# A change to a kernel

A Trainium2 kernel in Tile. Each change is traced through the code before it is run; then its result is given, and at the end why.

## The inputs

From the reference program:

~~~python
D_MODEL = 1024
BATCH = 1
SEQ = 1024
DEPTH = 2
DEC_BATCH = 8
DEC_SEQ = 1
PAST_LEN = 8192
PAGE_SIZE = 128
N_MIXERS = 2
N_RET_LAYERS = (DEPTH + 1) // 2
N_MLP_LAYERS = DEPTH // 2
RET_HEADS = 4
RET_DK = D_MODEL // RET_HEADS
RET_DV = 2 * RET_DK
RET_QKW = RET_HEADS * RET_DK
RET_VW = RET_HEADS * RET_DV
RET_CHUNK = 128
ROPE_BASE = 10000.0
MLP_WIDTH = 2 * D_MODEL
MLP_GROUPS = 8
MLP_GW = MLP_WIDTH // MLP_GROUPS
MLP_CHUNK = 128
ALPHA = (2 * DEPTH) ** 0.25
BETA = (8 * DEPTH) ** -0.25
LN_EPS = 1e-5
kernel_name = 'retnet_gmlp_interleaved_step'
_first_inputs = setup_inputs
_narrow_inputs = setup_inputs
~~~

The reference program's inputs, by name, type and shape:

~~~text
x_prompt: float32 [1, 1024, 1024]
x_sample: float32 [8, 1, 1024]
state_ret: float32 [1, 8, 4, 256, 512]
ln_gain: float32 [2, 1024]
ln_bias: float32 [2, 1024]
w_in_ret: float32 [1, 1024, 6144]
gn_gain_ret: float32 [1, 2048]
w_out_ret: float32 [1, 2048, 1024]
w_in_mlp: float32 [1, 1024, 6144]
ln_gain_mlp: float32 [1, 2048]
ln_bias_mlp: float32 [1, 2048]
w_spatial: float32 [1, 8, 128, 128]
b_spatial: float32 [1, 8, 128]
w_out_mlp: float32 [1, 2048, 1024]
~~~

## The kernel

This version passes the check below. Parts that the changes do not touch are left out, as marked.

~~~python
import math
from contextlib import ExitStack
import numpy as np
import concourse.bass as bass
import concourse.tile as tile
from concourse import mybir
from concourse._compat import with_exitstack
from concourse.masks import make_identity
F32 = mybir.dt.float32
F32R = mybir.dt.float32r
AF = mybir.ActivationFunctionType
ALU = mybir.AluOpType
PSUM = bass.MemoryType.PSUM
DRAM = bass.MemoryType.DRAM
D = 1024
SEQ = 1024
NB = 8
T = SEQ + NB
H = 4
DV = 512
KT = 8
TB = SEQ // 128
CH = 256
NCH = SEQ // CH
GR = 8
MW = 2048
PAST = 8192
ALPHA = 4.0 ** 0.25
EPS = 1e-5
CW = 344
HT = T // 2
NSLOT = 48
GAMMA = [1.0 - 2.0 ** (-5.0 - h) for h in range(H)]
@with_exitstack
def retnet_gmlp_step(ctx: ExitStack, tc: tile.TileContext, a, o):
    nc = tc.nc
    act, dve, pool, pe, sp = nc.scalar, nc.vector, nc.gpsimd, nc.tensor, nc.sync
    ctx.enter_context(tc.manual_schedule())
    const = ctx.enter_context(tc.tile_pool(name="const", bufs=1))
    big = ctx.enter_context(tc.tile_pool(name="big", bufs=NSLOT))
    small = ctx.enter_context(tc.tile_pool(name="small", bufs=2))
    psp = ctx.enter_context(tc.tile_pool(name="psp", bufs=8, space=PSUM))
    dram = ctx.enter_context(tc.tile_pool(name="dram", bufs=1, space=DRAM))
    def S(name, shape=(128, T), dt=F32):
        return big.tile(list(shape), dt, tag="s", name=name)
    def PS(name):
        return psp.tile([128, 512], F32, tag="ps", name=name)
    def f(ap):
        return ap.bitcast(F32)
    def mm(out, lhs, rhs, start, stop, skip=False):
        pe.matmul(out, lhs, rhs, start=start, stop=stop, skip_group_check=skip)
    def mm3(out, lh, ll, rh, rl, start, stop, skip=False):
        mm(out, lh, rh, start, False, skip)
        mm(out, lh, rl, False, False, skip)
        mm(out, ll, rh, False, stop, skip)
    ident = const.tile([128, 128], F32, name="ident")
    make_identity(nc, ident)
    warm = psp.tile([128, 512], F32, tag="ps", name="warm")
    for _ in range(8):
        pe.transpose(warm[:, :128], ident, ident)
    mhalf = const.tile([128, 8], F32, name="mhalf")
    pool.memset(mhalf, -0.5)
    gneg = const.tile([128, 2 * H], F32, name="gneg")
    epsg = const.tile([128, 2 * H], F32, name="epsg")
    gng = const.tile([128, 16], F32, name="gng")
    bsp = const.tile([128, GR], F32, name="bsp")
    w00 = const.tile([NB, GR], F32, name="w00")
    b00 = const.tile([NB, GR], F32, name="b00")
    xd = const.tile([128, KT, 16], F32R, name="xd")
    yd = const.tile([128, 16, 16], F32R, name="yd")
    gd = const.tile([128, 16, NB], F32, name="gd")
    ydT = const.tile([128, 16, NB], F32, name="ydT")
    qd_dec = const.tile([128, H, 2, NB], F32, name="qd_dec")
    kd_dec = const.tile([128, H, 2, NB], F32, name="kd_dec")
    onehot = const.tile([128, NB * NB], F32R, name="onehot")
    pool.memset(f(onehot), 0.0)
    pool.memset(f(onehot)[:, 0:NB * NB:NB + 1], 1.0)
    mdT = const.tile([128, 16, NB], F32, name="mdT")
    vst = const.tile([128, TB, GR, 6], F32, name="vst")
    vmv = const.tile([128, TB, 2], F32, name="vmv")
    vrs = const.tile([128, TB], F32, name="vrs")
    qk_s = [dram.tile([128, 4, SEQ], F32, name=f"qk_s{h}") for h in range(H)]
    v_s = [dram.tile([128, TB, DV], F32, name=f"v_s{h}") for h in range(H)]
    g_s = [dram.tile([128, 4, SEQ], F32, name=f"g_s{h}") for h in range(H)]
    vd_s = [dram.tile([NB, DV], F32, name=f"vd_s{h}") for h in range(H)]
    x1_s = dram.tile([TB, 128, D], F32, name="x1_s")
    x1d_s = dram.tile([NB, D], F32, name="x1d_s")
    gv_s = [dram.tile([128, TB, 256], F32, name=f"gv_s{g}") for g in range(GR)]
    y_s = [dram.tile([128, 4, SEQ], F32, name=f"y_s{q}") for q in range(4)]
    raw, W = {}, {}
    NP = a["w"].shape[0]
    def wload(p):
        if p >= NP:
            return
        for half in range(2):
            wload_half(p, half)
    def wload_half(p, half):
        t = S(f"wr{p}_{half}", (128, 1024))
        sp.dma_start(t, a["w"][p, half])
        raw.setdefault(p, []).append(t)
    def wsplit(p, part, eng=dve):
        if p >= NP:
            return
        half, lo = divmod(part, 2)
        src = raw[p][half]
        if lo == 0:
            t = S(f"wh{p}_{half}", (128, 1024), F32R)
            act.copy(t, src)
            W.setdefault(p, []).append([t])
        else:
            t = S(f"wl{p}_{half}", (128, 1024), F32R)
            eng.tensor_tensor(t, src, f(W[p][half][0]), ALU.subtract)
            W[p][half].append(t)
    HOLD_LOAD, HOLD_SPLIT = (24, 25, 31, 32, 33, 63), (24, 31, 32, 63)
    PAIRS = (2, 6, 10, 14)
    later = []
    def run_later():
        todo, later[:] = later[:], []
        for fn in todo:
            fn()
# ... lines 121 to 145 left out
    def wk(p, kt, n_kt_half, cols):
        half, k = divmod(kt, n_kt_half)
        hh, ll = W[p][half]
        return hh[:, k * cols:(k + 1) * cols], ll[:, k * cols:(k + 1) * cols]
    def fm_piece(p, xh, xl, evac, kt_outer=False, per_group=None):
        def one(ps, kt, blk, c):
            wh, wl = wk(p, kt, 4, 256)
            wh, wl = wh[:, blk * 128:blk * 128 + 128], wl[:, blk * 128:blk * 128 + 128]
            sl = slice(c * CW, (c + 1) * CW)
            mm3(ps[:, :CW], wh, wl, xh[kt][:, sl], xl[kt][:, sl], kt == 0, kt == KT - 1)
# ... lines 156 to 165 left out
        for c in range(3):
# ... lines 167 to 175 left out
            evac(c, pss[0], pss[1])
    def tm_piece(p, xh, xl, xdec, evac, evac_dec, hook=None):
        n = 512 if p in PAIRS else 256
        def wt(kt):
            return wk(p + kt // 4, kt % 4, 2, 512) if p in PAIRS else wk(p, kt, 4, 256)
# ... lines 181 to 190 left out
        ps = PS(f"tmd{p}")
# ... lines 192 to 196 left out
    def dec_fold(ps, n, name, then):
        t16 = small.tile([16, 512], F32, tag="t16", bufs=1, name=f"t16{name}")
        t8 = small.tile([NB, 512], F32, tag="t8", bufs=1, name=f"t8{name}")
        r8 = small.tile([NB, 512], F32, tag="r8", name=f"r8{name}")
        act.copy(t16[:, :n], ps[:16, :n])
        act.dma_start(t8[:, :n], t16[8:16, :n])
        def add():
            dve.tensor_tensor(r8[:, :n], t16[:8, :n], t8[:, :n], ALU.add)
            then(r8)
        later.append(add)
    def rstd_of(var, eps, np_, n, name):
        t = small.tile([128, 8], F32, tag="rs_t", name=f"rst{name}")
        r = small.tile([128, 8], F32, tag="rs_r", name=f"rsr{name}")
        if isinstance(eps, float):
            dve.tensor_scalar(t[:np_, :n], var, eps, None, ALU.add)
        else:
            dve.tensor_tensor(t[:np_, :n], var, eps, ALU.add)
        pool.tensor_tensor(r[:np_, :n], t[:np_, :n], mhalf[:np_, :n], ALU.pow)
        return r
# ... lines 216 to 218 left out
    def cuts(n, k):
        return [slice(i * (n // k), (i + 1) * (n // k)) for i in range(k)]
# ... lines 221 to 223 left out
    def xload(kt, k=1):
        xr[kt] = S(f"xr{kt}")
        for cs in cuts(T, k):
            sp.dma_start(xr[kt][:, cs], a["xT"][kt][:, cs])
    def w0load(kt):
        cs = slice(kt * 256, (kt + 1) * 256)
        sp.dma_start(w0[:, cs], a["w"][0, 0][:, cs])
    def w0split(kt):
        cs = slice(kt * 256, (kt + 1) * 256)
        act.copy(w0h[:, cs], w0[:, cs])
        dve.tensor_tensor(w0l[:, cs], w0[:, cs], f(w0h[:, cs]), ALU.subtract)
# ... lines 235 to 248 left out
        eng = dve if kt % 2 == 0 or kt == 1 else pool
# ... lines 250 to 269 left out
    def rotary(p, h, is_k):
        st = {}
        def evac(c, p1, p2):
            if c == 0:
                st["o"] = (S(f"ro{p}_0"), S(f"ro{p}_1"))
# ... lines 275 to 285 left out
            def dec():
                for b, t in enumerate((o1, o2)):
                    sp.dma_start(qk_s[h][:, 2 * is_k + b, :], t[:, :SEQ])
                    td = t[:, SEQ:T]
                    if is_k:
                        pool.tensor_scalar(kd_dec[:, h, b, :], td, 1.0 / 16.0, None, ALU.mult)
                    else:
                        pool.tensor_copy(qd_dec[:, h, b, :], td)
            later.append(lambda: later.append(dec))
        return evac
    def v_evac(p, h):
        st = {}
        def evac(i, ps):
            if i % 2 == 0:
                st["t"] = S(f"v{p}_{i}", (128, 2, DV))
            t = st["t"]
            act.activation(t[:, i % 2, :], ps, AF.Copy, scale=gneg[:, 2 * h + i % 2:2 * h + i % 2 + 1])
            if i % 2 == 1:
                sp.dma_start(v_s[h][:, i - 1:i + 1, :], t)
        def dec(ps):
            dec_fold(ps, DV, f"v{p}", lambda r: sp.dma_start(vd_s[h], r))
        return evac, dec
    def g_evac(p, h, part):
        st = {}
        def evac(c, p1, p2):
            if c == 0:
                st["t"] = (S(f"g{p}_0"), S(f"g{p}_1"))
            sl = slice(c * CW, (c + 1) * CW)
            for b, ps in enumerate((p1, p2)):
                t = st["t"][b]
                act.activation(t[:, sl], ps[:, :CW], AF.Silu)
                if c == 2:
                    sp.dma_start(g_s[h][:, 2 * part + b, :], t[:, :SEQ])
                    act.copy(gd[:, 4 * h + 2 * part + b, :], t[:, SEQ:T])
        return evac
    dec_ps, vbc, U = {}, {}, {}
    NU = H * NB
    def dec_load(n):
        if n >= NU:
            return
        h, b = divmod(n, NB)
        if b % 2 == 0:
            vbc[n // 2] = S(f"vbc{n}", (128, 2, DV))
            sp.dma_start(vbc[n // 2], vd_s[h][b:b + 2, :].partition_broadcast(128))
        U[n] = {"s": S(f"s0_{n}", (128, 2, DV))}
        sp.dma_start(U[n]["s"], a["state"][b, h].rearrange("(d p) e -> p d e", p=128))
    def dec_update(n):
        if n >= NU:
            return
        h, b = divmod(n, NB)
        s = U[n]["s"]
        t = S(f"dt{n}", (128, 2, DV))
        vb = vbc[n // 2][:, b % 2, :]
        for d in range(2):
            act.activation(t[:, d, :], vb, AF.Copy, scale=kd_dec[:, h, d, b:b + 1])
        dve.scalar_tensor_tensor(s, s, GAMMA[h], t, ALU.mult, ALU.add)
        sp.dma_start(o["rs"][b, h].rearrange("(d p) e -> p d e", p=128), s)
    def dec_contract(n):
        if not 0 <= n < NU:
            return
        h, b = divmod(n, NB)
        s = U[n].pop("s")
        w = U[n]["w"] = S(f"dw{n}", (128, 2, DV))
        act.activation(w[:, 1, :], s[:, 1, :], AF.Copy, scale=qd_dec[:, h, 1, b:b + 1])
        dve.scalar_tensor_tensor(w[:, 0, :], s[:, 0, :], qd_dec[:, h, 0, b:b + 1], w[:, 1, :], ALU.mult, ALU.add)
    def dec_split(n):
        if not 0 <= n < NU:
            return
        w = U[n].pop("w")[:, 0, :]
        hl = U[n]["hl"] = S(f"dhl{n}", (128, 2, DV), F32R)
        act.copy(hl[:, 0, :], w)
        pool.tensor_tensor(hl[:, 1, :], w, f(hl[:, 0, :]), ALU.subtract)
    def dec_mm(n):
        if not 0 <= n < NU:
            return
        h, b = divmod(n, NB)
        hl = U.pop(n)["hl"]
        if b == 0:
            dec_ps[h] = PS(f"dps{h}")
        z = onehot[:, b * NB:(b + 1) * NB]
        mm(dec_ps[h][:NB, :], z, hl[:, 0, :], b == 0, False)
        mm(dec_ps[h][:NB, :], z, hl[:, 1, :], False, b == NB - 1)
        if b == NB - 1:
            later.append(lambda: dec_norm(h))
    def dec_step(n):
        dec_mm(n - 3)
        dec_load(n + 1)
        dec_split(n - 2)
        dec_contract(n - 1)
        dec_update(n)
    def dec_norm(h):
        st = small.tile([128, 2, 6], F32, tag="st", bufs=4, name=f"dst{h}")
        mv = small.tile([128, 2, 2], F32, tag="mv", bufs=3, name=f"dmv{h}")
        ps = dec_ps.pop(h)[:NB, :]
        dve.bn_stats(st[:NB, 0, :], ps)
        dve.bn_aggr(mv[:NB, 0, :], st[:NB, 0, :])
        rs = rstd_of(mv[:NB, 0, 1:2], EPS, NB, 1, f"d{h}")
        def norm():
            r = small.tile([NB, 512], F32, tag="r8", name=f"don{h}")
            dve.tensor_scalar(r, ps, mv[:NB, 0, 0:1], rs[:NB, 0:1], ALU.subtract, ALU.mult)
            later.append(lambda: later.append(lambda: dec_y(h, r)))
        later.append(norm)
    def dec_y(h, r):
        ps = PS(f"dyt{h}")
        for e in range(4):
            pe.transpose(ps[:, e * NB:(e + 1) * NB], r[:, e * 128:(e + 1) * 128], ident[:NB, :NB])
        for e in range(4):
            eb = 4 * h + e
            dve.tensor_scalar(ydT[:, eb, :], ps[:, e * NB:(e + 1) * NB], gng[:, eb:eb + 1], None, ALU.mult)
    def dec_gate():
        dve.tensor_tensor(ydT, ydT, gd, ALU.mult)
        dve.tensor_copy(yd[:, :, 0:8], ydT)
        dve.tensor_tensor(yd[:, :, 8:16], ydT, f(yd[:, :, 0:8]), ALU.subtract)
    yT, RC = {}, {}
    NS = H * NCH
    R = [dict() for _ in range(NS + 3)]
    def r_load(n):
        if n >= NS:
            return
        h, c = divmod(n, NCH)
        r = R[n]
        r["qk"] = S(f"qk{n}", (128, 4, CH))
        r["v"] = S(f"vv{n}", (128, 2, DV))
        r["g"] = S(f"gg{n}", (128, 4, CH))
        sp.dma_start(r["qk"], qk_s[h][:, :, c * CH:(c + 1) * CH])
        sp.dma_start(r["v"], v_s[h][:, 2 * c:2 * c + 2, :])
        sp.dma_start(r["g"], g_s[h][:, :, c * CH:(c + 1) * CH])
    def r_split(n):
        if n >= NS:
            return
        r = R[n]
        for k in ("qk", "v"):
            hh = S(f"{k}h{n}", (128, 1024), F32R)
            ll = S(f"{k}l{n}", (128, 1024), F32R)
            src = r[k].rearrange("p a b -> p (a b)")
            act.copy(hh, src)
            pool.tensor_tensor(ll, src, f(hh), ALU.subtract)
            r[k + "h"], r[k + "l"] = hh, ll
# ... lines 424 to 428 left out
        ps = PS(f"kt{n}")
# ... lines 430 to 441 left out
        hh, ll = r["qkh"], r["qkl"]
# ... lines 443 to 484 left out
    def r_inner(n):
        r = R[n]
        c = n % NCH
        r["o"] = [PS(f"o{n}_{ib}") for ib in range(2)]
        phl, vh, vl = r["p"], r["vh"], r["vl"]
        for ib in range(2):
            for jb in range(ib + 1):
                cs = slice((ib + jb) * 128, (ib + jb + 1) * 128)
                vs = slice(jb * DV, (jb + 1) * DV)
                mm3(r["o"][ib], phl[:, 0, cs], phl[:, 1, cs], vh[:, vs], vl[:, vs], jb == 0, c == 0 and jb == ib)
    def r_cross(n):
        r = R[n]
        if n % NCH == 0:
            return
        sh, sl = r["s"]
        for ib in range(2):
            for d in range(2):
                qs = slice(d * CH + ib * 128, d * CH + (ib + 1) * 128)
                mm3(r["o"][ib], r["qkh"][:, qs], r["qkl"][:, qs], sh[:, d, :], sl[:, d, :], False, d == 1)
    def r_stat(n):
        if n < 0:
            return
        h, c = divmod(n, NCH)
        r = R[n]
        st = small.tile([128, 2, 6], F32, tag="st", bufs=4, name=f"st{n}")
        mv = small.tile([128, 2, 2], F32, tag="mv", bufs=3, name=f"mv{n}")
        for ib in range(2):
            dve.bn_stats(st[:, ib, :], r["o"][ib])
        for ib in range(2):
            dve.bn_aggr(mv[:, ib, :], st[:, ib, :])
        r["mv"], r["rs"] = mv, rstd_of(mv[:, :, 1], epsg[:, 2 * h:2 * h + 2], 128, 2, f"n{n}")
    def r_on(n):
        if n < 0:
            return
        r = R[n]
        rs = r["rs"]
        nb = small.tile([128, 2], F32, tag="nb", name=f"nb{n}")
        dve.scalar_tensor_tensor(nb, r["mv"][:, :, 0], -1.0, rs[:, 0:2], ALU.mult, ALU.mult)
        on = S(f"on{n}", (128, 2, DV))
        for ib in range(2):
            act.activation(on[:, ib, :], r["o"][ib], AF.Identity, bias=nb[:, ib:ib + 1], scale=rs[:, ib:ib + 1])
        r["on"] = on
    def r_y(n):
        if n < 0:
            return
        h, c = divmod(n, NCH)
        r = R[n]
        on = r["on"]
# ... lines 533 to 541 left out
                dve.scalar_tensor_tensor(yT[eb // 4, c][:, eb % 4, :], ps[:, e * CH:(e + 1) * CH],
                                         gng[:, eb:eb + 1], r["g"][:, 2 * ep + e, :], ALU.mult, ALU.mult)
        r.clear()
    class OutProj:
        def __init__(self, p0, ysrc, yload, ydec, xres, xdres, layer):
            self.p0, self.ysrc, self.yload, self.ydec = p0, ysrc, yload, ydec
            self.xres, self.xdres, self.layer = xres, xdres, layer
            self.st = {}
            self.pre, self.yhl, self.dps, self.L = {}, {}, [], {}
        def ysplit(self, q, t2):
            if q > 3:
                return
            src = self.ysrc(q, t2)
            hh = S(f"yh{self.p0}_{q}_{t2}", (128, 4, 256), F32R)
            ll = S(f"yl{self.p0}_{q}_{t2}", (128, 4, 256), F32R)
            act.copy(hh, src)
            (pool if t2 % 2 else dve).tensor_tensor(ll, src, f(hh), ALU.subtract)
            self.yhl[q, t2] = (hh, ll)
        def pre_load(self, tb):
            if tb < TB:
                t = self.pre[tb] = S(f"pre{self.p0}_{tb}", (128, D))
                sp.dma_start(t, self.xres[tb * 128:(tb + 1) * 128, :])
            elif tb == TB:
                t = self.pre[tb] = S(f"pred{self.p0}", (NB, D))
                sp.dma_start(t, self.xdres)
        def group(self, q, n, tb):
            pp = self.p0 + 2 * q + n
            ps = PS(f"op{pp}_{tb}")
            hh, ll = self.yhl[q, tb // 2]
            sl = slice((tb % 2) * 128, (tb % 2) * 128 + 128)
            for k in range(4):
                wh, wl = wk(pp, k, 2, 512)
                mm3(ps, hh[:, k, sl], ll[:, k, sl], wh, wl, k == 0, k == 3)
            dst = self.pre[tb][:, n * 512:(n + 1) * 512]
            if q == 0:
                dve.scalar_tensor_tensor(dst, dst, ALPHA, ps, ALU.mult, ALU.add)
            else:
                dve.tensor_tensor(dst, dst, ps, ALU.add)
            if q == 3:
                self.ln_half(tb, n)
        def dec_group(self, q, n):
            pp = self.p0 + 2 * q + n
            for k in range(4):
                wh, wl = wk(pp, k, 2, 512)
                lhs = self.ydec[:, 4 * q + k, :]
                mm(self.dps[n][:16, :], lhs, wh, q == 0 and k == 0, False)
                mm(self.dps[n][:16, :], lhs, wl, False, q == 3 and k == 3)
        def dec_pre(self, n):
            dst = self.pre[TB][:, n * 512:(n + 1) * 512]
            dec_fold(self.dps[n], 512, f"pd{self.p0}_{n}",
                     lambda r: dve.scalar_tensor_tensor(dst, dst, ALPHA, r, ALU.mult, ALU.add))
        def ln_half(self, tb, i):
            np_ = NB if tb == TB else 128
            if i == 0:
                self.st[tb] = small.tile([128, 2, 6], F32, tag="st", bufs=4, name=f"lst{self.p0}_{tb}")
            dve.bn_stats(self.st[tb][:np_, i, :], self.pre[tb][:, i * 512:(i + 1) * 512])
        def ln_stats(self, tb):
            np_ = NB if tb == TB else 128
            st = self.st.pop(tb)
            mv = small.tile([128, 2, 2], F32, tag="mv", bufs=3, name=f"lmv{self.p0}_{tb}")[:, 0]
            dve.bn_aggr(mv[:np_], st[:np_])
            self.L[tb] = mv, rstd_of(mv[:np_, 1:2], EPS, np_, 1, f"l{self.p0}_{tb}")
        def ln_apply(self, tb, fin, cuts=1):
# ... lines 605 to 611 left out
            for cs in cut:
                act.activation(t[:, cs], t[:, cs], AF.Copy, scale=rs[:np_, 0:1])
            def add(eng):
                for cs in cut:
                    eng.tensor_tensor(t[:, cs], t[:, cs], bias[:, cs], ALU.add)
                    fin(tb, t, cs)
            return add
        def run(self, fin, extra, last, early=None):
            p0 = self.p0
            self.dps = [PS(f"pd{p0}_{n}") for n in range(2)]
# ... lines 622 to 680 left out
    x1d = const.tile([128, KT, 16], F32R, name="x1d")
    def fin_b(tb, t, cs):
        sp.dma_start(x1_s[tb] if tb < TB else x1d_s, t)
        x1["pend"].append((tb, t))
    X, XR = {}, {}
    def x_cells(d, key, name, dt):
        d[key] = [S(f"{name}_{kp}", (128, 2, HT), dt) for kp in range(2)]
        return d[key]
    def x_op(key, kt, sl):
        hh, ll = X[key]
        return hh[kt // 2][:, kt % 2, sl], ll[kt // 2][:, kt % 2, sl]
    def x1_half(i):
        for j in range(2):
            x_cells(XR, (i, j), f"x1r{i}{j}", F32)
            X[f"a{i}{j}"] = [[S(f"x1{n}{i}{j}_{kp}", (128, 2, HT), F32R) for kp in range(2)] for n in "hl"]
    def x1_transpose():
        tb, t = x1["pend"].pop(0)
        if tb in (0, 4):
            x1_half(tb // 4)
        if tb == TB:
            ps = PS("xtd")
            for k in range(KT):
                pe.transpose(ps[:, k * NB:(k + 1) * NB], t[:, k * 128:(k + 1) * 128], ident[:NB, :NB])
            pk = ps[:, :KT * NB].rearrange("p (k t) -> p k t", k=KT)
            xdr = x1["d"] = small.tile([128, KT, NB], F32, tag="xdr", bufs=1, name="xdr")
            act.copy(xdr, pk)
            act.copy(x1d[:, :, 0:8], pk)
            dve.tensor_tensor(x1d[:, :, 8:16], pk, f(x1d[:, :, 0:8]), ALU.subtract)
            return
        i, col = tb // 4, (tb % 4) * 128
        sl = slice(col, col + 128)
        for j in range(2):
            ps = PS(f"xt{tb}_{j}")
            for k in range(4):
                pe.transpose(ps[:, k * 128:(k + 1) * 128], t[:, (j * 4 + k) * 128:(j * 4 + k + 1) * 128], ident)
            hh, ll = X[f"a{i}{j}"]
            for kp in range(2):
                p2 = ps[:, kp * 256:kp * 256 + 256].rearrange("p (k t) -> p k t", k=2)
                act.copy(hh[kp][:, :, sl], p2)
                dve.tensor_tensor(ll[kp][:, :, sl], p2, f(hh[kp][:, :, sl]), ALU.subtract)
                if i == 0:
                    act.copy(XR[i, j][kp][:, :, sl], p2)
    def x1_dec(i):
        sl, ds = slice(HT - 4, HT), slice(4 * i, 4 * i + 4)
        for j in range(2):
            for kp in range(2):
                k2 = slice(4 * j + 2 * kp, 4 * j + 2 * kp + 2)
                hh, ll = X[f"a{i}{j}"]
                pool.tensor_copy(hh[kp][:, :, sl], f(x1d[:, k2, ds]))
                pool.tensor_copy(ll[kp][:, :, sl], f(x1d[:, k2, 8 + 4 * i:12 + 4 * i]))
                if i == 0:
                    pool.tensor_copy(XR[i, j][kp][:, :, sl], x1["d"][:, k2, ds])
    def x1_raw(j, kp):
        hh, ll = X[f"a1{j}"]
        dve.tensor_tensor(XR[1, j][kp], f(hh[kp]), f(ll[kp]), ALU.add)
    def x1_sum(key, part):
        kp, sub = divmod(part, 2)
        dst, in0, in1, op = {"s1": ((1, 0), (1, 0), (1, 1), ALU.add), "s2": ((1, 0), (1, 0), (0, 0), ALU.subtract),
                             "s3": ((0, 0), (1, 1), (1, 0), ALU.subtract),
                             "s4": ((0, 1), (0, 1), (1, 0), ALU.subtract)}[key]
        if part == 0:
            X[key] = [[S(f"x{key}{n}_{k}", (128, 2, HT), F32R) for k in range(2)] for n in "hl"]
        r = XR[dst][kp]
        if sub == 0:
            dve.tensor_tensor(r, XR[in0][kp], XR[in1][kp], op)
            act.copy(X[key][0][kp], r)
        else:
            dve.tensor_tensor(X[key][1][kp], r, f(X[key][0][kp]), ALU.subtract)
    def extra_b(tb):
        if tb >= 3:
            x1_transpose()
        if tb == 7:
            x1_transpose()
        if tb == 0:
            wload(32)
        if tb == 5:
            wload(33)
        if 2 <= tb <= 5:
            wsplit(32, tb - 2, eng=pool)
    def ysrc_b(q, t2):
        return yT.pop((q, t2))
    outb = OutProj(24, ysrc_b, lambda q, t2: None, yd, a["x"], a["xs"], 0)
    def dhook(p):
        def hook(g):
            if p >= 5:
                if p == 5 and g == 0:
                    dec_load(0)
                if p in PAIRS:
                    if g % 2:
                        dec_step(2 * (p - 5) + g // 2)
                elif g in (1, 4):
                    dec_step(2 * (p - 5) + (g == 4))
            if p == 23:
# ... lines 774 to 797 left out
        for part in range(2):
# ... lines 799 to 834 left out
    def r_last(q, n, tb):
        if q == 0 and n == 0 and tb == 3:
            r_y(NS - 1)
    outb.run(fin_b, extra_b, False, r_last)
    vd = [S(f"vd{i}", (NB, 1024)) for i in range(2)]
    def gv_dec(g, w):
        def dec(ps):
            dec_fold(ps, w, f"gv{g}", lambda r: act.activation(
                vd[g // 4][:, (g % 4) * 256:(g % 4) * 256 + w], r[:, :w], AF.Gelu))
        return dec
    def gv_evac(g):
        st = {}
        def evac(i, ps):
            if i % 4 == 0:
                st["t"] = S(f"gv{g}_{i}", (128, 4, 256))
            t = st["t"]
            act.activation(t[:, i % 4], ps[:, :256], AF.Gelu)
            dve.bn_stats(vst[:, i, g, :], t[:, i % 4, :])
            if i % 4 == 3:
                sp.dma_start(gv_s[g][:, i - 3:i + 1, :], t)
        return evac
# ... lines 856 to 865 left out
        ps = PS(f"tmd{p}")
# ... lines 867 to 870 left out
    PRODUCTS = ("p5", "p1", "p3", "p6", "p2", "p7", "p4")
    XKEY = {"p5": "s1", "p1": "a00", "p3": "s4", "p6": "s2", "p2": "a01", "p7": "s3", "p4": "a11"}
    OUT = {"p5": (1, 1), "p1": (0, 0), "p3": (0, 1), "p6": (0, 1), "p2": (0, 0), "p7": (1, 1), "p4": (1, 0)}
    BANK = {"p5": "c", "p3": "c", "p2": "b", "p1": "a", "p6": "a", "p7": "a", "p4": "a"}
    def products(units):
        seq = []
        for n, u in enumerate(units):
            own = [(u, k) for k in (PRODUCTS if n else ("p1", "p2", "p5", "p3", "p6", "p7", "p4"))]
            if n:
                seq.insert(len(seq) - 1, own.pop(0))
            seq += own
        return seq
    class Unit:
        FIRST = ("p5", "p1", "p2")
        def __init__(self, p, n):
            self.p, self.n, self.ps, self.op, self.q = p, n, {}, {}, {}
        def low(self, k, src):
            h, l = self.op[k]
            dve.tensor_tensor(l, src, f(h), ALU.subtract)
    class TmUnit(Unit):
        STEPS, PARTS = 4, ((0,), (1,), (2,), ())
        def load(self):
            self.b, self.seen = {}, set()
            for j, n in ((0, 1), (0, 0), (1, 1), (1, 0)):
                t = self.b[j, n] = S(f"wr{self.p}_{j}{n}", (128, 1024))
                sp.dma_start(t, a["w"][self.p + n, j])
        def prep(self, k, part):
            b = self.b
            if part == 0:
                if k == "p5":
                    b["t1"] = S(f"wt{self.p}_1", (128, 1024))
                    dve.tensor_tensor(b["t1"], b[0, 1], b[0, 0], ALU.subtract)
                if k == "p3":
                    b["t3"] = S(f"wt{self.p}_3", (128, 1024))
                    dve.tensor_tensor(b["t3"], b[1, 1], b[0, 1], ALU.subtract)
                if k == "p6":
                    dve.tensor_tensor(b[0, 1], b[1, 1], b["t1"], ALU.subtract)
                if k == "p4":
                    dve.tensor_tensor(b[1, 0], b[1, 0], b[0, 1], ALU.subtract)
            src = b[{"p5": "t1", "p1": (0, 0), "p3": (1, 1), "p6": (0, 1), "p2": (1, 0), "p7": "t3", "p4": (1, 0)}[k]]
            if part == 1:
                self.op[k] = [S(f"w{n}{self.p}_{k}", (128, 1024), F32R) for n in "hl"]
                act.copy(self.op[k][0], src)
            if part == 2:
                self.low(k, src)
# ... lines 916 to 931 left out
        def cell(self, i, n):
            if (i, n) not in self.q:
                self.q[i, n] = S(f"gv{self.n}_{i}{n}", (128, 4, 256))
            return self.q[i, n]
        def evac(self, k, h, ps):
# ... lines 937 to 946 left out
            if h == 1:
                later.append(lambda: self.out(i, n, k != "p4"))
        def out(self, i, n, gelu):
            t = self.cell(i, n)
            if gelu:
                act.activation(t, t, AF.Gelu)
            def stats():
                for b in range(4):
                    dve.bn_stats(vst[:, 4 * i + b, self.n + n, :], t[:, b, :])
                sp.dma_start(gv_s[self.n + n][:, 4 * i:4 * i + 4, :], t)
            later.append(stats)
        def dec(self, k):
            where = {"p5": ((0, 1),), "p1": ((0, 0), (0, 1)), "p3": ((1, 1),), "p2": ((1, 0),)}.get(k, ())
            head = not hasattr(self, "dps")
            if head:
                self.dps = PS(f"tmd{self.p}")
            for m, (j, n) in enumerate(where):
                out = self.dps[:16, n * 256:n * 256 + 256]
                start = head and m == 0
                for kt in range(4):
                    ws = slice(kt * 256, kt * 256 + 256)
                    for hl, w in enumerate(self.op[k]):
                        mm(out, x1d[:, 4 * j + kt, :], w[:, ws], start and kt == 0 and hl == 0,
                           kt == 3 and hl == 1, skip=not start)
            if where:
                self.seen.add(k)
                if len(self.seen) == 4:
                    gv_dec(self.n, 512)(self.dps)
    class FmUnit(Unit):
        STEPS, PARTS = 2, ((0, 1), (2, 3))
        BY_DMA = ("p5", "p6", "p7", "p4")
        def load(self):
            self.b = {}
            for j in range(2):
                t = S(f"wr{self.p}_{j}", (128, 2, 512))
                sp.dma_start(t, a["w"][self.p, j])
                for n in range(2):
                    self.b[j, n] = t[:, n, :]
        def prep(self, k, part):
            b = self.b
            if part == 0:
                if k == "p5":
                    t = S(f"wt{self.p}_1", (128, 2, 512))
                    b["t1"], b["t3"] = t[:, 0, :], t[:, 1, :]
                    dve.tensor_tensor(b["t1"], b[0, 1], b[0, 0], ALU.subtract)
                    dve.tensor_tensor(b["t3"], b[1, 1], b[0, 1], ALU.subtract)
                if k == "p6":
                    dve.tensor_tensor(b[0, 1], b[1, 1], b["t1"], ALU.subtract)
                if k == "p4":
                    dve.tensor_tensor(b[1, 0], b[1, 0], b[0, 1], ALU.subtract)
            src = b[{"p5": "t1", "p1": (0, 0), "p3": (1, 1), "p6": (0, 1), "p2": (1, 0), "p7": "t3", "p4": (1, 0)}[k]]
            if part == 1:
                t = S(f"w{self.p}_{k}", (128, 2, 512), F32R)
                self.op[k] = t[:, 0, :], t[:, 1, :]
                act.copy(t[:, 0, :], src)
            if part == 2:
                if k in self.BY_DMA:
                    act.mul(self.op[k][1], src, -1.0)
                else:
                    self.low(k, src)
            if part == 3 and k in self.BY_DMA:
                pool.dma_start(self.op[k][1], src, accum_op=ALU.add)
        def step(self, k, c):
# ... lines 1010 to 1015 left out
            for kt in range(4):
                ws = slice(kt * 128, kt * 128 + 128)
                mm3(ps, wh[:, ws], wl[:, ws], *x_op(XKEY[k], kt, sl), first and kt == 0, kt == 3, skip=not first)
            i, n = OUT[k]
            if k == "p5":
                if c == 0:
                    self.q = [S(f"{s}{self.n}") for s in "us"]
            t = self.q[n][:, i * HT + c * 258:i * HT + c * 258 + 258]
            if k in ("p5", "p1", "p3"):
                act.copy(t, ps)
            elif k == "p4":
                act.activation(t, ps, AF.Gelu)
            else:
                dve.tensor_tensor(t, t, ps, ALU.add)
            if c == 1:
                u, s = self.q
                if k == "p7" and self.n % 2:
                    later.append(lambda: act.activation(s, s, AF.Silu))
                if k == "p4":
                    def out():
                        act.activation(u[:, :HT], u[:, :HT], AF.Gelu)
                        if self.n % 2 == 0:
                            act.activation(s, s, AF.Silu)
                        later.append(lambda: dve.tensor_tensor(u, u, s, ALU.mult))
                    later.append(out)
    X1_SUMS = {10: (("s1", 0),), 12: (("s1", 2),), 13: (("s1", 1),), 14: (("s1", 3),), 16: (("s2", 0),),
               17: (("s2", 2),), 18: (("s4", 0),), 19: (("s4", 2),), 20: (("s4", 1),), 21: (("s4", 3),),
               23: (("s2", 1),), 24: (("s2", 3),), 25: (("s3", 0),), 26: (("s3", 2),), 27: (("s3", 1),),
               28: (("s3", 3),)}
    def hook_x1(s):
        if s in (1, 2, 4):
            x1_transpose()
        if s == 5:
            x1_dec(0)
            x1_dec(1)
        if 8 <= s < 12:
            x1_raw(s % 2, (s - 8) // 2)
        for key, part in X1_SUMS.get(s, ()):
            x1_sum(key, part)
        if 3 <= s <= 6:
            wsplit(33, s - 3)
    tms = [TmUnit(34 + 2 * m, 2 + 2 * m) for m in range(3)]
    fms = [FmUnit(40 + fb, fb) for fb in range(2 * GR)]
    LEAD, LOAD = 8, 16
    seq = products(tms + fms)
    first, at, n = {}, {}, 16
    for u, k in seq:
        first[u, k] = n
        n += u.STEPS
    for (u, k), n in first.items():
        if k == "p5":
            at.setdefault(n - LOAD if u is not tms[0] else 0, []).append(u.load)
        for m, parts in enumerate(u.PARTS):
            for part in parts:
                at.setdefault(n - LEAD + m, []).append(lambda u=u, k=k, part=part: u.prep(k, part))
    def before(s):
        run_later()
        for fn in at.pop(s, ()):
            fn()
    def hook(s):
        before(s)
        hook_x1(s)
    for g in range(2):
        tm_plain(32 + g, g, lambda i, g=g: hook(8 * g + i))
    def v_stats():
        for tb in range(TB):
            dve.bn_aggr(vmv[:, tb, :], vst[:, tb, :, :])
        rs = rstd_of(vmv[:, :, 1], EPS, 128, 8, "v")
        later.append(lambda: later.append(lambda: dve.tensor_copy(vrs, rs)))
    VD = {}
    def vd_stats():
        dst = small.tile([128, 4, 6], F32, tag="dst4", bufs=1, name="vdst")
        dmv = small.tile([128, 2, 2], F32, tag="dmv4", bufs=1, name="vdmv")
        for i in range(4):
            dve.bn_stats(dst[:NB, i, :], vd[i // 2][:, (i % 2) * 512:(i % 2 + 1) * 512])
        dve.bn_aggr(dmv[:NB, 0, :], dst[:NB, :, :])
        VD["m"] = dmv
        drs = rstd_of(dmv[:NB, 0, 1:2], EPS, NB, 1, "vd")
        VD["r"] = small.tile([128, 8], F32, tag="drs4", bufs=1, name="vdrs")
        dve.tensor_copy(VD["r"][:NB, 0:1], drs[:NB, 0:1])
    def vd_load(i):
        gb = S(f"vdg{i}", (NB, 1024))
        bb = S(f"vdb{i}", (NB, 1024))
        sl = slice(i * 1024, (i + 1) * 1024)
        sp.dma_start(gb, a["mlng"][0, sl].partition_broadcast(NB))
        sp.dma_start(bb, a["mlnb"][0, sl].partition_broadcast(NB))
        VD[i] = (gb, bb)
    def vd_norm(i):
        gb, bb = VD[i]
        sl = slice(i * 1024, (i + 1) * 1024)
        t = vd[i]
        dve.scalar_tensor_tensor(t, t, VD["m"][:NB, 0, 0:1], gb, ALU.subtract, ALU.mult)
        dve.scalar_tensor_tensor(t, t, VD["r"][:NB, 0:1], bb, ALU.mult, ALU.add)
        sp.dma_start(o["mv"][:, sl], t)
        m = VD["d", i] = S(f"md{i}", (NB, 1024))
        for g in range(4):
            cs = slice(g * 256, (g + 1) * 256)
            gg = 4 * i + g
            dve.tensor_scalar(m[:, cs], t[:, cs], w00[:, gg:gg + 1], b00[:, gg:gg + 1], ALU.mult, ALU.add)
    def vd_tr(i):
        m = VD["d", i]
        ps = PS(f"md{i}")
        for k in range(8):
            pe.transpose(ps[:, k * NB:(k + 1) * NB], m[:, k * 128:(k + 1) * 128], ident[:NB, :NB])
        act.copy(mdT[:, 8 * i:8 * i + 8, :], ps[:, :8 * NB].rearrange("p (k t) -> p k t", k=8))
    y1d = const.tile([128, 16, 16], F32R, name="y1d")
    G = [dict() for _ in range(GR + 2)]
    def s_load(g):
        if g >= GR:
            return
        G[g]["v"] = []
        for half in range(2):
            t = S(f"lv{g}_{half}", (128, 4, 256))
            sp.dma_start(t, gv_s[g][:, half * 4:half * 4 + 4, :])
            G[g]["v"].append(t)
        gbw = S(f"gbw{g}", (128, 640))
        gt, bt, wr = gbw[:, 0:256], gbw[:, 256:512], gbw[:, 512:640]
        sp.dma_start(gt, a["mlng"][0, g * 256:(g + 1) * 256].partition_broadcast(128))
        sp.dma_start(bt, a["mlnb"][0, g * 256:(g + 1) * 256].partition_broadcast(128))
        sp.dma_start(wr, a["wsT"][g])
        G[g].update(gt=gt, bt=bt, wr=wr)
    def s_prep(g, part):
        if g >= GR:
            return
        q = G[g]
        if part == 0:
            wr = q["wr"]
            pool.affine_select(out=wr, in_=wr, pattern=[[1, 128]], compare_op=ALU.is_ge, fill=0.0, base=0,
                               channel_multiplier=-1)
            wh = small.tile([128, 128], F32R, tag="wsh", name=f"wsh{g}")
            wl = small.tile([128, 128], F32R, tag="wsl", name=f"wsl{g}")
            act.copy(wh, wr)
            dve.tensor_tensor(wl, wr, f(wh), ALU.subtract)
            q["w"] = (wh, wl)
            q["vhl"] = []
        half, k = divmod(part, 4)
        t = q["v"][half]
        tb = half * 4 + k
        dve.scalar_tensor_tensor(t[:, k, :], t[:, k, :], vmv[:, tb, 0:1], q["gt"], ALU.subtract, ALU.mult)
        dve.scalar_tensor_tensor(t[:, k, :], t[:, k, :], vrs[:, tb:tb + 1], q["bt"], ALU.mult, ALU.add)
        if k == 3:
            hh = S(f"vh{g}_{half}", (128, 4, 256), F32R)
            ll = S(f"vl{g}_{half}", (128, 4, 256), F32R)
            act.copy(hh, t)
            act.mul(ll, t, -1.0)
            pool.dma_start(ll, t, accum_op=ALU.add)
            q["vhl"].append((hh, ll))
    def s_mix(g):
        q = G[g]
        wh, wl = q["w"]
        q["m"] = []
        for half in range(2):
            hh, ll = q["vhl"][half]
            t = S(f"mx{g}_{half}", (128, 4, 256))
            for c in range(2):
                ps = PS(f"mx{g}_{half}_{c}")
                mm3(ps, wh, wl, hh[:, 2 * c:2 * c + 2, :], ll[:, 2 * c:2 * c + 2, :], True, True)
                act.activation(t[:, 2 * c:2 * c + 2, :], ps.rearrange("p (a b) -> p a b", a=2), AF.Identity,
                               bias=bsp[:, g:g + 1])
            q["m"].append(t)
    def s_y(g, blk):
        q = G[g]
        fb = 2 * g + blk
        ug = fms[fb].q[0]
        for half in range(2):
            ps = PS(f"yt{g}_{blk}_{half}")
            for k in range(4):
                pe.transpose(ps[:, k * 128:(k + 1) * 128], q["m"][half][:, k, blk * 128:(blk + 1) * 128], ident)
            if half == 0:
                y = q["yt"] = S(f"yy{g}_{blk}", (128, 1024))
            dve.tensor_tensor(y[:, half * 512:(half + 1) * 512], ps, ug[:, half * HT:half * HT + 512], ALU.mult)
        sp.dma_start(y_s[fb // 4][:, fb % 4, :], y)
        t = small.tile([128, NB], F32, tag="ydt", name=f"ydt{fb}")
        ugd = ug.rearrange("p (i t) -> p i t", i=2)[:, :, 512:HT]
        dve.tensor_tensor(t.rearrange("p (i t) -> p i t", i=2), mdT[:, fb, :].rearrange("p (i t) -> p i t", i=2), ugd,
                          ALU.mult)
        dve.tensor_copy(y1d[:, fb, 0:8], t)
        dve.tensor_tensor(y1d[:, fb, 8:16], t, f(y1d[:, fb, 0:8]), ALU.subtract)
    YC = {}
    def yload_c(q, t2):
        if q > 3:
            return
        t = YC[q, t2] = S(f"ly{q}_{t2}", (128, 4, 256))
        sp.dma_start(t, y_s[q][:, :, t2 * 256:(t2 + 1) * 256])
    outc = OutProj(56, lambda q, t2: YC.pop((q, t2)), yload_c, y1d, x1_s.rearrange("t p d -> (t p) d"), x1d_s, 1)
    PREP0 = [(0, o) for o in range(11, 16)] + [(1, o) for o in range(3)]
    def hook_c2(fb, o):
        g, odd = divmod(fb, 2)
        if fb == 0:
            if o == 0:
                s_load(0)
            if o == 2:
                vd_load(0)
            if o == 4:
                vd_stats()
                vd_load(1)
            if o == 8:
                v_stats()
            if o in (7, 9):
                vd_norm((o - 7) // 2)
            if o == 12:
                vd_tr(0)
            if o == 14:
                vd_tr(1)
        if g == 0:
            if (fb, o) in PREP0:
                s_prep(0, PREP0.index((fb, o)))
            if (fb, o) == (1, 5):
                s_load(1)
            if (fb, o) == (1, 9):
                s_mix(0)
            if (fb, o) == (1, 12):
                s_y(0, 0)
            if odd and o in (10, 11, 12, 13):
                s_prep(1, o - 10)
        elif odd:
            if o == 0:
                s_load(g + 1)
            if o == 2:
                s_mix(g)
            if o in (4, 6, 8, 10):
                s_prep(g + 1, (o - 4) // 2)
        if g and not odd and o in (0, 2, 4, 6):
            s_prep(g, 4 + o // 2)
        if o == 7 and fb > 1:
            s_y((fb - 1) // 2, (fb - 1) % 2)
        if fb == 2 * GR - 1:
            if o == 4:
                wload(56)
            if o in (6, 7, 8, 9):
                wsplit(56, o - 6)
                yload_c(0, o - 6)
            if o == 10:
                wload(57)
            if 10 <= o < 14:
                outc.ysplit(0, o - 10)
            if o == 13:
                outc.pre_load(0)
                outc.pre_load(1)
    period = {}
    for fb in range(2 * GR):
        end = first[fms[fb + 1], "p5"] if fb + 1 < 2 * GR else first[fms[fb], "p5"] + 18
        for s in range(first[fms[fb], "p5"], end):
            period[s] = fb, s - first[fms[fb], "p5"]
    for u, k in seq:
        for i in range(u.STEPS):
# ... lines 1262 to 1266 left out
    for _ in range(4):
        run_later()
    def last_y(q, n, tb):
        if q == 0 and n == 0 and tb in (2, 4):
            s_y(GR - 1, tb // 2 - 1)
    def fin_c(tb, t, cs):
        sp.dma_start(o["ys"] if tb == TB else o["yp"][tb * 128:(tb + 1) * 128, cs], t[:, cs] if tb < TB else t)
    outc.run(fin_c, lambda tb: None, True, last_y)
def _arrays(inp):
    c = np.ascontiguousarray
# ... lines 1277 to 1279 left out
    def w_in(w):
        n = w.shape[1] // 256
        return w.reshape(2, 4, 128, n, 256).transpose(3, 0, 2, 1, 4).reshape(n, 2, 128, 1024)
    def w_out(w):
        return w.reshape(4, 2, 2, 128, 2, 512).transpose(0, 4, 1, 3, 2, 5).reshape(8, 2, 128, 1024)
    def w_pair(w):
        n = w.shape[1] // 512
        return w.reshape(2, 2, 2, 128, n, 512).transpose(4, 0, 1, 3, 2, 5).reshape(2 * n, 2, 128, 1024)
    def w_both(u, g):
        w = np.stack([u.reshape(2, 4, 128, 16, 128), g.reshape(2, 4, 128, 16, 128)])
        return w.transpose(4, 1, 3, 0, 2, 5).reshape(16, 2, 128, 1024)
# ... lines 1291 to 1327 left out
_OUT = {"yp": (SEQ, D), "ys": (NB, D), "rp": (H, 256, DV), "rs": (NB, H, 256, DV), "mv": (NB, MW)}
def kernel(**inputs):
    import concourse.bacc as bacc
    from concourse.bass_utils import run_bass_kernel_spmd
    arrays = _arrays(inputs)
    nc = bacc.Bacc("TRN2", target_bir_lowering=False, num_devices=1, dynamic_dma_scratch_size=4096)
    a = {k: nc.dram_tensor("in_" + k, v.shape, F32, kind="ExternalInput").ap() for k, v in arrays.items()}
    o = {k: nc.dram_tensor("out_" + k, s, F32, kind="ExternalOutput").ap() for k, s in _OUT.items()}
    with tile.TileContext(nc) as tc:
        retnet_gmlp_step(tc, a, o)
    r = run_bass_kernel_spmd(nc, [{"in_" + k: v for k, v in arrays.items()}], core_ids=[0]).results[0]
    return (r["out_yp"].reshape(1, SEQ, D), r["out_ys"].reshape(NB, 1, D), r["out_rp"].reshape(1, 1, H, 256, DV),
            r["out_rs"].reshape(1, NB, H, 256, DV), r["out_mv"].reshape(1, NB, 1, MW))
~~~

## The check

Each version is built for the chip and then run in the instruction-level simulator with its race detector on. The run must end, and the outputs must be finite and agree with the reference within bounds. A version can fail by a data race, a semaphore race, a deadlock, NaN or inf, wrong values, a read of memory that it has not written, or a refusal by the build. The simulator fills memory that was never written with NaN and refuses most reads of bytes that still belong to an earlier tile. Tile gives a tile its slot at its first write; tiles of one tag take their slots in the order in which the code first writes them, while other ready work may be reordered; a deadlock over slots is found when the kernel is built. The race detector takes semaphore waits and drains, with what follows from them, as order. Queue order serves between TensorE's matmuls and transposes, except in the row-tile case below; on another engine it does not order a compute instruction's write after an earlier compute instruction's read, whatever the distance. It also counts as data races, when nothing orders them, two engines on one PSUM bank and 32-partition quadrant, reads included; two matmuls from different row tiles of one tiling mode into one bank and quadrant; and two Pool instructions in which different Q7 cores both read or both write the same 16 partitions, the cores being counted from each operand's start partition. A wait on an engine's compute instruction covers its earlier compute instructions. Most reads of SBUF or PSUM bytes last written under another tensor's name are refused, padding included.

## Change 1, to the kernel above

~~~diff
--- before.py
+++ after.py
@@ -29,7 +29,7 @@
 EPS = 1e-5
 CW = 344
 HT = T // 2
-NSLOT = 48
+NSLOT = 49
 GAMMA = [1.0 - 2.0 ** (-5.0 - h) for h in range(H)]
 @with_exitstack
 def retnet_gmlp_step(ctx: ExitStack, tc: tile.TileContext, a, o):
@@ -548,14 +548,14 @@
             self.xres, self.xdres, self.layer = xres, xdres, layer
             self.st = {}
             self.pre, self.yhl, self.dps, self.L = {}, {}, [], {}
-        def ysplit(self, q, t2):
+        def ysplit(self, q, t2, eng=None):
             if q > 3:
                 return
             src = self.ysrc(q, t2)
             hh = S(f"yh{self.p0}_{q}_{t2}", (128, 4, 256), F32R)
             ll = S(f"yl{self.p0}_{q}_{t2}", (128, 4, 256), F32R)
             act.copy(hh, src)
-            (pool if t2 % 2 else dve).tensor_tensor(ll, src, f(hh), ALU.subtract)
+            (eng or (pool if t2 % 2 else dve)).tensor_tensor(ll, src, f(hh), ALU.subtract)
             self.yhl[q, t2] = (hh, ll)
         def pre_load(self, tb):
             if tb < TB:
@@ -709,17 +709,20 @@
             return
         i, col = tb // 4, (tb % 4) * 128
         sl = slice(col, col + 128)
+        todo = []
         for j in range(2):
             ps = PS(f"xt{tb}_{j}")
             for k in range(4):
                 pe.transpose(ps[:, k * 128:(k + 1) * 128], t[:, (j * 4 + k) * 128:(j * 4 + k + 1) * 128], ident)
-            hh, ll = X[f"a{i}{j}"]
             for kp in range(2):
-                p2 = ps[:, kp * 256:kp * 256 + 256].rearrange("p (k t) -> p k t", k=2)
-                act.copy(hh[kp][:, :, sl], p2)
-                dve.tensor_tensor(ll[kp][:, :, sl], p2, f(hh[kp][:, :, sl]), ALU.subtract)
-                if i == 0:
-                    act.copy(XR[i, j][kp][:, :, sl], p2)
+                hh, ll = (X[f"a{i}{j}"][n][kp][:, :, sl] for n in range(2))
+                todo.append((ps[:, kp * 256:kp * 256 + 256].rearrange("p (k t) -> p k t", k=2), hh, ll, (j, kp)))
+                act.copy(hh, todo[-1][0])
+        for p2, hh, ll, _ in todo:
+            dve.tensor_tensor(ll, p2, f(hh), ALU.subtract)
+        if i == 0:
+            for p2, _, _, (j, kp) in todo:
+                act.copy(XR[i, j][kp][:, :, sl], p2)
     def x1_dec(i):
         sl, ds = slice(HT - 4, HT), slice(4 * i, 4 * i + 4)
         for j in range(2):
@@ -734,7 +737,7 @@
         hh, ll = X[f"a1{j}"]
         dve.tensor_tensor(XR[1, j][kp], f(hh[kp]), f(ll[kp]), ALU.add)
     def x1_sum(key, part):
-        kp, sub = divmod(part, 2)
+        kp, sub = divmod(part, 3)
         dst, in0, in1, op = {"s1": ((1, 0), (1, 0), (1, 1), ALU.add), "s2": ((1, 0), (1, 0), (0, 0), ALU.subtract),
                              "s3": ((0, 0), (1, 1), (1, 0), ALU.subtract),
                              "s4": ((0, 1), (0, 1), (1, 0), ALU.subtract)}[key]
@@ -743,6 +746,7 @@
         r = XR[dst][kp]
         if sub == 0:
             dve.tensor_tensor(r, XR[in0][kp], XR[in1][kp], op)
+        elif sub == 1:
             act.copy(X[key][0][kp], r)
         else:
             dve.tensor_tensor(X[key][1][kp], r, f(X[key][0][kp]), ALU.subtract)
@@ -974,7 +978,7 @@
                     gv_dec(self.n, 512)(self.dps)
     class FmUnit(Unit):
         STEPS, PARTS = 2, ((0, 1), (2, 3))
-        BY_DMA = ("p5", "p6", "p7", "p4")
+        BY_DMA = ("p3", "p2", "p7")
         def load(self):
             self.b = {}
             for j in range(2):
@@ -1038,10 +1042,13 @@
                             act.activation(s, s, AF.Silu)
                         later.append(lambda: dve.tensor_tensor(u, u, s, ALU.mult))
                     later.append(out)
-    X1_SUMS = {10: (("s1", 0),), 12: (("s1", 2),), 13: (("s1", 1),), 14: (("s1", 3),), 16: (("s2", 0),),
-               17: (("s2", 2),), 18: (("s4", 0),), 19: (("s4", 2),), 20: (("s4", 1),), 21: (("s4", 3),),
-               23: (("s2", 1),), 24: (("s2", 3),), 25: (("s3", 0),), 26: (("s3", 2),), 27: (("s3", 1),),
-               28: (("s3", 3),)}
+    X1_SUMS = {}
+    for n, (key, part) in {10: ("s1", 0), 11: ("s1", 3), 13: ("s1", 2), 14: ("s1", 5), 15: ("s2", 0), 16: ("s2", 3),
+                           18: ("s4", 0), 19: ("s4", 3), 20: ("s4", 2), 21: ("s4", 5), 23: ("s2", 2), 24: ("s2", 5),
+                           25: ("s3", 0), 26: ("s3", 3), 28: ("s3", 2), 29: ("s3", 5)}.items():
+        X1_SUMS.setdefault(n, []).append((key, part))
+        if part % 3 == 0:
+            X1_SUMS.setdefault(n + 1, []).append((key, part + 1))
     def hook_x1(s):
         if s in (1, 2, 4):
             x1_transpose()
@@ -1065,9 +1072,10 @@
     for (u, k), n in first.items():
         if k == "p5":
             at.setdefault(n - LOAD if u is not tms[0] else 0, []).append(u.load)
+        lead = LEAD + (4 if isinstance(u, FmUnit) and k in u.BY_DMA else 0)
         for m, parts in enumerate(u.PARTS):
             for part in parts:
-                at.setdefault(n - LEAD + m, []).append(lambda u=u, k=k, part=part: u.prep(k, part))
+                at.setdefault(n - lead + m, []).append(lambda u=u, k=k, part=part: u.prep(k, part))
     def before(s):
         run_later()
         for fn in at.pop(s, ()):
@@ -1198,7 +1206,8 @@
         t = YC[q, t2] = S(f"ly{q}_{t2}", (128, 4, 256))
         sp.dma_start(t, y_s[q][:, :, t2 * 256:(t2 + 1) * 256])
     outc = OutProj(56, lambda q, t2: YC.pop((q, t2)), yload_c, y1d, x1_s.rearrange("t p d -> (t p) d"), x1d_s, 1)
-    PREP0 = [(0, o) for o in range(11, 16)] + [(1, o) for o in range(3)]
+    PREP0 = [(0, 11), (0, 13), (0, 15), (1, 1), (1, 3), (1, 5), (1, 7), (1, 9)]
+    PREP1 = [(1, 11), (1, 13), (2, 1), (2, 3), (2, 5), (2, 7), (2, 9), (2, 11)]
     def hook_c2(fb, o):
         g, odd = divmod(fb, 2)
         if fb == 0:
@@ -1211,23 +1220,17 @@
                 vd_load(1)
             if o == 8:
                 v_stats()
-            if o in (7, 9):
-                vd_norm((o - 7) // 2)
-            if o == 12:
-                vd_tr(0)
-            if o == 14:
-                vd_tr(1)
+        if (fb, o) in ((1, 2), (4, 2)):
+            vd_norm(fb // 4)
+        if (fb, o) in ((1, 10), (4, 10)):
+            vd_tr(fb // 4)
+        if (fb, o) in PREP0:
+            s_prep(0, PREP0.index((fb, o)))
+        if (fb, o) in PREP1:
+            s_prep(1, PREP1.index((fb, o)))
         if g == 0:
-            if (fb, o) in PREP0:
-                s_prep(0, PREP0.index((fb, o)))
             if (fb, o) == (1, 5):
                 s_load(1)
-            if (fb, o) == (1, 9):
-                s_mix(0)
-            if (fb, o) == (1, 12):
-                s_y(0, 0)
-            if odd and o in (10, 11, 12, 13):
-                s_prep(1, o - 10)
         elif odd:
             if o == 0:
                 s_load(g + 1)
@@ -1235,20 +1238,24 @@
                 s_mix(g)
             if o in (4, 6, 8, 10):
                 s_prep(g + 1, (o - 4) // 2)
-        if g and not odd and o in (0, 2, 4, 6):
+        elif g > 1 and o in (0, 2, 4, 6):
             s_prep(g, 4 + o // 2)
+        if (fb, o) == (2, 0):
+            s_mix(0)
+        if (fb, o) == (2, 4):
+            s_y(0, 0)
         if o == 7 and fb > 1:
             s_y((fb - 1) // 2, (fb - 1) % 2)
         if fb == 2 * GR - 1:
             if o == 4:
                 wload(56)
             if o in (6, 7, 8, 9):
-                wsplit(56, o - 6)
+                wsplit(56, o - 6, eng=pool)
                 yload_c(0, o - 6)
             if o == 10:
                 wload(57)
             if 10 <= o < 14:
-                outc.ysplit(0, o - 10)
+                outc.ysplit(0, o - 10, pool)
             if o == 13:
                 outc.pre_load(0)
                 outc.pre_load(1)
~~~

### Trace

1. Hunks in order.
- `NSLOT` 48→49: one more slot of tag "s".
- `ysplit` gains `eng`.
- `x1_transpose`: all high copies, then all subtracts, then the `XR` copies; two "ps" banks.
- `x1_sum`: three sub-parts per `kp`.
- `BY_DMA` becomes p3, p2, p7.
- `X1_SUMS` rebuilt over steps 10–29.
- `lead` 12 for the `BY_DMA` products of `FmUnit`.
- `PREP0`/`PREP1`; `vd_norm`, `vd_tr`, `s_mix(0)`, `s_y(0, 0)` move later.
- `wsplit(56)` and `ysplit(0)` subtract on `pool`.

2. SBUF, bytes per partition. Slots: 49×1032×4 = 202272. Printed const tiles: 7776. Printed small tags, padded to 32 bytes: t16 2048, t8 2048, r8 4096, wsh/wsl 2048, the rest 1024, total 11264. Sum 221312. The Trainium skill ("SBUF — State Buffer") gives 224 KiB active, 229376; less `dynamic_dma_scratch_size=4096` leaves 225280. Margin: about 3,800 bytes. Tiles in left-out lines cannot be added, so the printed lines fit and a refusal stays possible.

3. `x1_transpose`. The generator is unpacked at once, so `j` and `kp` are current; `todo` holds four entries. Do ScalarE and VectorE meet on one bank? Per bank the order is PE write, two `act.copy`, two subtracts, two `XR` copies. Each subtract reads `f(hh)`, and Tile serialises same-bank pairs of engines within a tile. `xt{tb}_0` now lives until the last copies, so two of eight banks are held, which leaves six.

4. `X1_SUMS` by hand. 10: s1 add kp0. 11: s1 copy kp0, add kp1. 12: copy kp1. 13, 14: lows. 15: s2 subtract kp0. 16: copy kp0, subtract kp1. 17: copy. 18–21: s4, with 20 holding copy kp1 then low kp0. 23, 24: s2 lows. 25–29: s3. The add at 11 needs `XR[1, 1][1]`: `x1_raw(1, 1)` is called earlier in the same `hook_x1(11)`. s2 overwrites `XR[1, 0]` at 15 and 16, after the s1 lows at 13 and 14. s3 overwrites `XR[0, 0]` after s2 read it. First uses: p5 (s1) at 24, p3 (s4) at 28, p6 (s2) at 32, p7 (s3) at 36, all later. The loop calling the hook from step 16 on is left out. `n` is reset by `first, at, n = {}, {}, 16`.

5. `FmUnit.prep`, with P the first step of p5 (fb ≥ 1). Products: p5 P, previous p4 P+2, p1 P+4, p3 P+6, p6 P+8, p2 P+10, p7 P+12, own p4 P+16. Load at P−16. Prep: p5 P−8 (writes t1, t3), p3 P−6, p1 P−4, p2 P−2, p6 and p7 P, p4 P+8. Is `b[1, 0]` overwritten under p2's DMA? The DMA is traced at P−1 and p4's subtract at P+8, so Tile holds the write behind the DMA's completion. `b[1, 1]` is never modified; t3 precedes p7 by eight steps. `act.mul(..., -1.0)` plus the accumulate gives src minus the high part for any product. The Trainium skill ("DMA: Bandwidth & Descriptors") puts accumulate and cast on GpSimd, which issues this DMA.

6. `hook_c2`. Period 0 has 16 steps and period 1 has 14, so (0,15) and (1,13) occur. `vrs` is copied at (0,10), first read at (0,11). `s_prep(0)` ends at (1,9); `s_mix(0)` at (2,0). `s_load(1)` at (1,5); `s_prep(1)` runs (1,11) to (2,11); `s_mix(1)` at (3,2). `elif g > 1` excludes fb 2, so no part runs twice. Group 2: parts 0–3 in fb 3, 4–7 in fb 4. `s_y(0, 0)` at (2,4) reads u0, final at (1,5); `s_y(0, 1)` at (2,7) reads u1, final at (2,5). `mdT[:, 0:8]` is written at (1,10), and `mdT[:, 8:16]` at (4,10), first read at (9,7). The third `wsh` tile comes at (3,4), after both mixes, so `bufs=2` suffices.

7. Slots in code order. `X` holds 7×4 = 28. Steady count at odd fb, o=2: 28, u/s 3, wr 4, vh/vl 4, next loads 3, mx 1, operands 6 = 49. The old lead gave 5 operands and 48, which agrees with both constants. The early periods exceed this. At (1,1): 28, vd tiles 6, group 0 tiles 5, u0/s0/s1 3, wr 4, wt 1, operands 7 = 54. At (2,0): 28+3+4+3+3+5+7+1 = 54. Does that deadlock?

8. A blocked write stalls only until other work releases a slot. Taking the strict case of code order per engine:
- At (1,0), 49 are live. PE runs p5(1), p4(0), p1(1) on at most six banks and frees three operands, for p6, p7 and s1.
- At (1,1), wt is freed. VectorE reaches `vd_norm(0)`, whose two in-place operations free `vdg0` and `vdb0`.
- At (1,5)–(1,8), PE frees p3, p6, `md0` and p2; the p4 subtract and low free both wr tiles of unit 1.
- At (1,12), PE runs the four `mx` groups and p5(2): 2+4+2 = 8 banks, exactly. That frees four vh/vl tiles and one operand.
- At (2,0), `mx0_0` makes 49; p4(1) finishing frees the slot for `mx0_1`.
Each stall has a release, with no slack at two points at least. The bank use of `step` is partly left out, so the bank counts come from `BANK`. Reordering of ready work adds releases, such as `vdg1` and `vdb1` by the in-place part of `vd_norm(1)`.

9. Pool subtracts. `wsplit(56)` reads raw and high weight tiles; `ysplit(0)` reads `YC` tiles from `yload_c`. All are SBUF, 128 partitions from partition 0, so each core keeps its own 16 partitions across neighbouring instructions. Each operand is written by DMA or `act.copy` under its own name first.

10. Weighing. No read before write, no wrong index and no unordered pair was found. Two possible failures remain, neither certain: a slot deadlock from the overshoot in periods 1–2, and an SBUF refusal if unseen tiles exceed about 3,800 bytes. The deadlock looks the likelier of the two. The riskiest new access is the first write of `mx0_0` at (2,0), which gets its slot once the `mm3` in `s_mix` releases the vh/vl tiles. The forecast is a narrow pass.

Verdict before the run: it passes the check (chance of passing: 50 in 100).

### Result

The version passed the check. It also gave the right result on a Trainium2 chip.

## Why change 1 passed

A near version deadlocked:

~~~text
DeadlockException: Deadlock detected!
Tile mx0_1_10600 (needed by I-10605, InstActivation from kernel.py::1181) is waiting for a slot of tag 's' of pool 'big' (bufs=48); all of that tag's slots are held by gbw1_10406, lv1_0_10402, lv1_1_10404, mx0_0_10589, s1_10321, u0_10010, u1_10320, vd1_7992, vdb1_10086, vdg1_10085, w42_p1_10499, w42_p2_10547, w42_p3_10461, w42_p6_10585, w42_p7_10587, wr42_0_10268, wr42_1_10270, wr43_0_10549, wr43_1_10551, wt42_1_10424, x1h00_0_7700, x1h00_1_7701, x1h01_0_7706, x1h01_1_7707, x1h11_0_7965, x1h11_1_7966, x1l00_0_7702, x1l00_1_7703, x1l01_0_7708, x1l01_1_7709, x1l11_0_7967, x1l11_1_7968, xs1h_0_83 [cut]
[cut]
~~~

From that version to this one:

~~~diff
--- before.py
+++ after.py
@@ -30,5 +30,5 @@
 CW = 344
 HT = T // 2
-NSLOT = 48
+NSLOT = 49
 GAMMA = [1.0 - 2.0 ** (-5.0 - h) for h in range(H)]
 @with_exitstack
~~~

The tight place is the pool `big`: every `S(...)` tile shares tag "s" with `bufs=NSLOT`. The rule comes from the check and the message: a tile takes its slot at its first write, and a build with no release left deadlocks, giving no program.

The near version differs only in `NSLOT = 48`. Its message stops at `mx0_1`, first written by the `act.activation` in `s_mix(0)` at `(fb, o) == (2, 0)`. The printed holders count as follows:
- `gbw1`, `lv1_0`, `lv1_1`: 3
- `mx0_0`: 1
- `s1`, `u0`, `u1`: 3
- `vd1`, `vdb1`, `vdg1`: 3, held until `vd_norm(1)` at (4, 2)
- five `w42_` operands: 5, with `w42_p2` and `w42_p7` prepared four steps early by `lead`
- four `wr` tiles and `wt42_1`: 5

That makes 20. The seven keys of `X` that `XKEY` names hold 4 tiles each, 28, of which the message prints 13 before it is cut. The total is 48, so `mx0_1` is the 49th. The `vh0`/`vl0` tiles, `w42_p5` and `w41_p4` are absent from the list, so those releases were already spent. The message is cut before it shows what the remaining holders wait on.

`NSLOT = 49` supplies exactly the missing slot. The extra 4128 bytes per partition fit, as the build shows.

The trace in hindsight. Steps 7–8 decided it: 54 at (2,0), less four vh/vl tiles, `w42_p5` and `w41_p4`, leaves 48, matching the message, and `mx0_1` needs the 49th. Step 8 is false in "Reordering of ready work adds releases, such as `vdg1` and `vdb1`": the message lists both as holders at the deadlock. Step 7 is false in "The old lead gave 5 operands and 48": with the old lead `p7` was prepared at P+4 and still needed `t3`, so the `wt` tile was live at o=2 and the same count gives 49. Step 10 is false in "riskiest new access is the first write of `mx0_0`": that tile held a slot even with 48; `mx0_1` was the one refused. Step 8's bank counts rested on the partly left-out `step`, and step 2's margin on the printed lines alone. The pass settles both doubts, the slot deadlock and the SBUF refusal.

To carry over. When a change prepares operands earlier or releases tiles later within one shared tag, list the live tiles at each new first write, remove only those freed by work that does not wait on that write, and compare the count with `bufs`. Count no release from code that itself waits on that write, by its data, by a slot or by its engine's written order.
